# A change to a kernel

A Trainium2 kernel in Tile. Each change is traced through the code before it is run; then its result is given, and at the end why.

## The inputs

From the reference program:

~~~python
D_MODEL = 1024
BATCH = 1
SEQ = 512
DEPTH = 1
CONV_CH = D_MODEL // 2
CONV_WIDTH = 31
N_HEADS = 8
HEAD_DIM = 64
ATTN_WIDTH = N_HEADS * HEAD_DIM
D_FF = ((8 * D_MODEL // 3 + 255) // 256) * 256
Q_BLOCK = 128
EPS = 1e-6
COL_SIZES = (2 * CONV_CH,
             ATTN_WIDTH,
             ATTN_WIDTH,
             ATTN_WIDTH,
             N_HEADS,
             D_MODEL,
             D_MODEL)
IN_COLS = sum(COL_SIZES)
COL_SPLITS = tuple(int(s) for s in np.cumsum(COL_SIZES)[:-1])
kernel_name = "hybrid_conformer_conv_fox_attention_swiglu"
_drawn_inputs = setup_inputs
def setup_inputs(seed: int = 0) -> dict:
    key = jax.random.key(seed)
    ks = jax.random.split(key, 20)
    f32 = jnp.float32
    def nrm(k, shape, fan_in):
        return jax.random.normal(k, shape, f32) * fan_in ** -0.5
    def gain(k, shape):
        return 1.0 + 0.02 * jax.random.normal(k, shape, f32)
    return {
        "x": jax.random.normal(ks[0], (BATCH, SEQ, D_MODEL), f32),
        "g_mix": gain(ks[1], (DEPTH, D_MODEL)),
        "w_in": nrm(ks[2], (DEPTH, D_MODEL, IN_COLS), D_MODEL),
        "b_forget": jax.random.uniform(ks[3], (DEPTH, N_HEADS), f32, 2.0, 5.0),
        "w_dw": nrm(ks[4], (DEPTH, CONV_WIDTH, CONV_CH), CONV_WIDTH),
        "b_dw": 0.02 * jax.random.normal(ks[5], (DEPTH, CONV_CH), f32),
        "g_conv_ln": gain(ks[6], (DEPTH, CONV_CH)),
        "b_conv_ln": 0.02 * jax.random.normal(ks[7], (DEPTH, CONV_CH), f32),
        "w_conv_out": nrm(ks[8], (DEPTH, CONV_CH, D_MODEL), CONV_CH),
        "g_q": gain(ks[9], (DEPTH, HEAD_DIM)),
        "g_k": gain(ks[10], (DEPTH, HEAD_DIM)),
        "w_attn_out": nrm(ks[11], (DEPTH, ATTN_WIDTH, D_MODEL), ATTN_WIDTH),
        "w_out": nrm(ks[12], (DEPTH, D_MODEL, D_MODEL), D_MODEL),
        "g_ffn": gain(ks[13], (DEPTH, D_MODEL)),
        "w_ffn_in": nrm(ks[14], (DEPTH, D_MODEL, 2 * D_FF), D_MODEL),
        "w_ffn_out": nrm(ks[15], (DEPTH, D_FF, D_MODEL), D_FF),
    }
def setup_inputs(seed=0):
    import zlib
    import numpy as np
    out = dict(_drawn_inputs(seed))
    spreads = {}
    factors = {'g_mix': 5.522,
     'b_dw': 10.492,
     'g_conv_ln': 20.209,
     'b_conv_ln': 48.698,
     'g_q': 8.0,
     'g_k': 8.0,
     'g_ffn': 10.351}
    for name, (base, spread) in spreads.items():
        noise = np.random.default_rng([zlib.crc32(name.encode()), seed]).standard_normal(out[name].shape)
        drawn = base * np.exp(spread * noise) if base else spread * noise
        out[name] = __import__('jax').numpy.asarray(drawn.astype(out[name].dtype))
    for name, factor in factors.items():
        out[name] = (out[name] * factor).astype(out[name].dtype)
    return out
~~~

## The kernel

This version passes the check below. Parts that the changes do not touch are left out, as marked.

~~~python
from contextlib import ExitStack, contextmanager
import concourse.bass as bass
import concourse.tile as tile
from concourse import mybir
from concourse._compat import with_exitstack
from concourse.masks import make_causal_mask, make_identity, make_upper_triangular
F32 = mybir.dt.float32
F32R = mybir.dt.float32r
BF16 = mybir.dt.bfloat16
AF = mybir.ActivationFunctionType
ALU = mybir.AluOpType
AX = mybir.AxisListType
P = 128
S = 512
NT = S // P
D = 1024
KT = D // P
CC = 512
NJ = CC // P
CW = 31
H = 8
HD = 64
AW = H * HD
DFF = 2816
NF = DFF // P
EPS = 1e-6
NEG = -1e30
A1, A2, Q0, K0, V0, GA0, GB0 = 0, 512, 1024, 1536, 2048, 2568, 3592
@with_exitstack
def hybrid_layer(ctx, tc, x, g_mix, w_in, b_forget, w_dw, b_dw, g_ln, b_ln, w_conv_out,
                 g_q, g_k, w_attn_out, w_out, g_ffn, w_ffn_in, w_ffn_out, out):
    nc = tc.nc
    A, G = nc.scalar, nc.gpsimd
    x, out = x[0], out[0]
    w_in, w_conv_out, w_attn_out = w_in[0], w_conv_out[0], w_attn_out[0]
    w_out, w_ffn_in, w_ffn_out = w_out[0], w_ffn_in[0], w_ffn_out[0]
    keep = ctx.enter_context(tc.tile_pool(name="keep", bufs=1))
    wp = ctx.enter_context(tc.tile_pool(name="wp", bufs=2))
    big = ctx.enter_context(tc.tile_pool(name="big", bufs=1))
    sm = ctx.enter_context(tc.tile_pool(name="sm", bufs=4))
    ps = ctx.enter_context(tc.tile_pool(name="ps", bufs=4, space=bass.MemoryType.PSUM))
    side = tc.alloc_tile_pool(name="side", bufs=1, side="right", reuse_waits="tile")
    ctx.enter_context(tc.manual_schedule())
    def acc(n=512):
        return ps.tile([P, n], F32, tag="acc", name="acc")
    def mx(n=512):
        return ps.tile([P, n], F32, tag="mx", name="mx")
    def slot(dt=F32, name="s2"):
        return big.tile([P, 542], dt, tag="s2", bufs=26, name=name)
    def g8(dt=F32, name="g8"):
        return side.tile([P, 4, 512], dt, tag="g8", bufs=5, name=name)
    def x4(dt=F32, name="x4"):
        return big.tile([P, D], dt, tag="x4", bufs=4, name=name)
    def wk(dt=F32, name="wk"):
        return big.tile([P, 512], dt, tag="wk", bufs=4, name=name)
    def split(hi, lo, src):
        A.copy(hi, src)
        V.tensor_tensor(lo, src, hi.bitcast(F32), op=ALU.subtract)
    class Line:
        now = 0
        threads = []
# ... lines 62 to 65 left out
        def pe_adds(cls, ns):
            cls.pe += ns
            while cls.filler and cls.ve <= cls.pe - cls.margin:
                ve = cls.ve
                if next(cls.filler, True):
                    cls.filler = None
                cls.ve += min(ve - cls.pe, 0)
        @classmethod
        def ve_adds(cls, ns):
            cls.ve = max(cls.ve, cls.pe) + ns
        @classmethod
        def spawn(cls, gen, delay=0, order=0):
            th = [cls.now + delay, gen, order]
            cls.threads.append(th)
            return th
        @classmethod
        def step(cls, th):
            try:
                th[0] = cls.now + next(th[1])
            except StopIteration:
                cls.threads.remove(th)
        @classmethod
        def tick(cls):
            cls.now += 1
            for th in sorted(cls.threads, key=lambda th: th[2]):
                while th in cls.threads and th[0] <= cls.now:
                    cls.step(th)
        @classmethod
        def join(cls, *ths):
            for th in ths:
                while th in cls.threads:
                    cls.pe = max(cls.pe, cls.ve)
                    cls.step(th)
    class Clocked:
        def __init__(self, engine, adds):
            self.engine, self.adds = engine, adds
        def __getattr__(self, name):
            f = getattr(self.engine, name)
            def call(out, *args, **kw):
                n = 1
                for d in out.shape[1:]:
                    n *= d
                self.adds(name, n, args)
                return f(out, *args, **kw)
            return call
    def v_adds(name, n, args):
        if name in ("tensor_reduce", "bn_stats"):
            n = 512
        Line.ve_adds((66 + n * (8 if name == "reciprocal" else 1)) / 0.96 + 20)
    def t_adds(name, n, args):
        if name == "transpose":
            Line.pe_adds(56 if args[0].dtype == F32R else 107)
        else:
            Line.pe_adds(max(n / 2.4, 107) if args[0].dtype == F32R else n / 0.6)
    V, T = Clocked(nc.vector, v_adds), Clocked(nc.tensor, t_adds)
    plan = []
    def add_group(w, kt, nk, c0, n, pair=None):
        first = len(plan)
        for k0 in range(0, kt, nk):
            plan.append(dict(w=w, k0=k0, nk=nk, c0=c0, n=n, pair=pair))
        return range(first, len(plan))
    ga1 = [add_group(w_in, KT, 4, A1 + j * P, P, A2 + j * P) for j in range(2)]
    ga2 = add_group(w_in, KT, 2, A1 + 256, 256, A2 + 256)
    gq = add_group(w_in, KT, 2, Q0, 512)
# ... lines 130 to 132 left out
    gg = [add_group(w_in, KT, 2, (GA0, GB0)[wh] + g * 512, 512) for wh, g in order_g]
    gya = [add_group(w_attn_out, 4, 2, g * 512, 512) for g in range(2)]
    gyc = [add_group(w_conv_out, 4, 2, g * 512, 512) for g in range(2)]
    go = [add_group(w_out, KT, 2, c * 512, 512) for c in range(2)]
    RAW = 3
    by_dma = [*range(gq[0], gg[0][0]), *range(gg[1][0], gg[-1][-1] + 1)]
    loaded, ready = [], []
    def halves(d):
        return [(0, d["c0"])] + ([(d["n"], d["pair"])] if d["pair"] is not None else [])
    def w_rows(d, c0):
        rows = d["w"][d["k0"] * P:(d["k0"] + d["nk"]) * P, :].rearrange("(k p) c -> p k c", p=P)
        return rows[:, :, c0:c0 + d["n"]]
    def load(i):
        while len(loaded) <= min(i, len(plan) - 1):
            d = plan[len(loaded)]
            n = d["n"]
            cols = n * (1 if d["pair"] is None else 2)
            raw = wp.tile([P, d["nk"], cols], F32, tag="raw", bufs=RAW, name="wraw")
            for at, c0 in halves(d):
                nc.sync.dma_start(raw[:, :, at:at + n], w_rows(d, c0))
            loaded.append(raw)
    def prepare(i):
        while len(ready) <= min(i, len(plan) - 1):
# ... lines 156 to 158 left out
            hi = wp.tile(list(raw.shape), F32R, tag="whi", bufs=3, name="whi")
            lo = wp.tile(list(raw.shape), F32R, tag="wlo", bufs=3, name="wlo")
# ... lines 161 to 169 left out
    def chunk(i):
        prepare(i + 2)
        load(i + 2 + RAW)
        d = plan[i]
        return ready[i][0], ready[i][1], d["k0"], d["nk"]
    def mm3(o, l_hi, l_lo, r_hi, r_lo, first, last):
        T.matmul(o, l_hi, r_hi, start=first, stop=False)
        T.matmul(o, l_hi, r_lo, start=False, stop=False)
        T.matmul(o, l_lo, r_hi, start=False, stop=last)
    def t_block(o, ch, col, r_of, k_end, passes=(0, 1, 2), by_k=True):
        hi, lo, k0, nk = ch
        if by_k and passes == (0, 1, 2):
            order = [(kk, p) for kk in range(nk) for p in passes]
        else:
            order = [(kk, p) for p in passes for kk in range(nk)]
        for kk, p in order:
            T.matmul(o, (hi, hi, lo)[p][:, kk, col:col + P], r_of(k0 + kk)[p == 1],
                     start=k0 + kk == 0 and p == 0, stop=k0 + kk == k_end and p == 2)
    def t_group(group, cols, r_of, done, before=None):
        bank = [acc() for _ in cols]
        k_end = plan[group[-1]]["k0"] + plan[group[-1]]["nk"] - 1
        for i in group:
            ch = chunk(i)
            if before:
                before(i)
            for s, col in enumerate(cols):
                t_block(bank[s], ch, col, r_of, k_end)
                if i == group[-1]:
                    done(s, bank)
                Line.tick()
    def n_group(group, l_of, done, tail=1, accs=acc):
        n = plan[group[0]]["n"]
        bank = [accs(n) for _ in range(NT)]
        k_end = plan[group[-1]]["k0"] + plan[group[-1]]["nk"] - 1
        def one(ch, t):
            hi, lo, k0, nk = ch
            for kk in range(nk):
                l_hi, l_lo = l_of(k0 + kk, t)
                mm3(bank[t], l_hi, l_lo, hi[:, kk, :], lo[:, kk, :], k0 + kk == 0, k0 + kk == k_end)
        body, last = group[:len(group) - tail], group[len(group) - tail:]
        for i in body:
            ch = chunk(i)
            for t in range(NT):
                one(ch, t)
                Line.tick()
        prepare(last[0] + 2)
        load(last[0] + 2 + RAW)
        chs = [ready[i] + (plan[i]["k0"], plan[i]["nk"]) for i in last]
        todo = [(t, ch) for t in range(NT) for ch in chs]
        for t, ch in todo:
            one(ch, t)
            if t == NT - 1 and (tail == 1 or ch is not chs[-1]):
                prepare(last[0] + 3 + [c is ch for c in chs].index(True))
            if ch is chs[-1]:
                done(t, bank[t])
            Line.tick()
    def gain_row(g, queue):
        rows = [slot(name="grow")[0:1, :512] for _ in range(2)]
        for c, r_ in enumerate(rows):
            queue.dma_start(r_, g[:, c * 512:(c + 1) * 512])
        return rows
    def gain_bcast(row, bank):
        res = []
        for c in range(2):
            b_ = bank()
            T.matmul(b_, onesr.bitcast(F32)[0:1, :], row[c], start=True, stop=True)
            res.append(b_)
        return res
    row = gain_row(g_mix, nc.sync)
    onesr = keep.tile([P, P], F32R, name="onesr")
    V.memset(onesr.bitcast(F32), 1.0)
    ident = keep.tile([P, P], F32, name="ident")
    make_identity(nc, ident)
    nhalf = keep.tile([P, 32], F32, name="nhalf")
    V.memset(nhalf, -0.5)
    xt = [x4(name=f"x{t}") for t in range(NT)]
    def load_x(t):
        for c in (0, 512):
            nc.sync.dma_start(xt[t][:, c:c + 512], x[t * P:(t + 1) * P, c:c + 512])
# ... lines 249 to 255 left out
    hT_hi = side.tile([P, KT, S], F32R, name="hT_hi")
    hT_lo = side.tile([P, KT, S], F32R, name="hT_lo")
    def rstd(ss, scale, n=1):
        ms = sm.tile([P, n], F32, tag=f"ms{n}", bufs=4 if n == 1 else 2, name="ms")
        V.tensor_scalar(ms, ss, scale, EPS, op0=ALU.mult, op1=ALU.add)
        return power(ms, n)
    def power(ms, n=1):
        r = sm.tile([P, n], F32, tag=f"rs{n}", bufs=4 if n == 1 else 2, name="rs")
        G.tensor_tensor(r, ms, nhalf[:, :n], op=ALU.pow)
        return r
    def half(tl, c):
        return tl[:, c * 512:c * 512 + 512]
    def mean_sq(dst, tl, c):
        junk = wk(BF16, name="junk")
        A.activation(junk, half(tl, c), AF.Square, scale=D ** -0.5, accum_out=dst[:, c:c + 1])
    def rstd2(ms2):
        ms = sm.tile([P, 1], F32, tag="ms1", name="ms")
        V.scalar_tensor_tensor(ms, ms2[:, 0:1], EPS, ms2[:, 1:2], op0=ALU.add, op1=ALU.add)
        return power(ms)
    def x_stats(t):
        ms2 = sm.tile([P, 2], F32, tag="ms2", name="ms2")
        for c in range(2):
            mean_sq(ms2, xt[t], c)
        return rstd2(ms2)
    def transpose4(src):
        pt = mx()
        for k in range(4):
            T.transpose(pt[:, k * P:(k + 1) * P], src[:, k * P:(k + 1) * P], ident)
        return pt
    def to_hT(t, c, pt, hi, lo):
        split(hi[:, c * 4:c * 4 + 4, t * P:(t + 1) * P], lo[:, c * 4:c * 4 + 4, t * P:(t + 1) * P],
              pt.rearrange("p (k c) -> p k c", c=P))
    def x_scale(t, c, inv):
        V.scalar_tensor_tensor(half(xt[t], c), half(xt[t], c), inv, g_ps[c], op0=ALU.mult, op1=ALU.mult)
    def x_rest(t):
        for c in range(2):
            x_scale(t, c, inv[t])
        yield 3
        for c in range(2):
            to_hT(t, c, transpose4(half(xt[t], c)), hT_hi, hT_lo)
    apad = [None] * NJ
    def conv_in(j, p1, p2, c0=0, n=S):
        sg = wk(name="sg")
        A.activation(sg[:, :n], p2, AF.Sigmoid)
        V.tensor_tensor(apad[j][:, 30 + c0:30 + c0 + n], p1, sg[:, :n], op=ALU.mult)
    for j in range(NJ):
        apad[j] = slot(name=f"apad{j}")
        G.memset(apad[j][:, :30], 0.0)
    def first_pairs(groups, r_hi, r_lo, late, done, early=None):
        (a0, a1), (b0, b1) = groups
        def ahead(i):
            prepare(i)
            load(i + RAW)
        ahead(a0)
        banks = {}
# ... lines 311 to 336 left out
    inv = [x_stats(0), None, None, None]
    x_scale(0, 0, inv[0])
    pt0 = [transpose4(half(xt[0], 0))]
    inv[1] = x_stats(1)
# ... lines 341 to 349 left out
    def x_second():
        pt = transpose4(half(xt[1], 1))
        prepare(1)
        ms2 = sm.tile([P, 2], F32, tag="ms2", name="ms2")
        mean_sq(ms2, xt[2], 0)
        to_hT(1, 1, pt, hT_hi, hT_lo)
        mean_sq(ms2, xt[2], 1)
        inv[2] = rstd2(ms2)
        inv[3] = x_stats(3)
# ... lines 359 to 361 left out
    identr = side.tile([P, P], F32R, name="identr")
    A.copy(identr, ident)
    prm_n = big.tile([34, CC], F32, tag="wk", bufs=4, name="prm_n")
# ... lines 365 to 368 left out
    gqk = side.tile([P, 2, HD], F32, name="gqk")
    G.dma_start(gqk[:, 0, :], g_q.broadcast_to([P, HD]))
    G.dma_start(gqk[:, 1, :], g_k.broadcast_to([P, HD]))
    bf = side.tile([P, H], F32, name="bf")
    G.dma_start(bf, b_forget.broadcast_to([P, H]))
    tri = big.tile([P, P], F32, tag="wk", bufs=4, name="tri")
    make_upper_triangular(nc, tri, 1.0, diag=True)
    mask = side.tile([P, S], F32, name="mask")
    G.memset(mask, 0.0)
    make_causal_mask(nc, mask[:, 384:512], NEG)
    trir = side.tile([P, P], F32R, name="trir")
    prm = side.tile([P, NJ, 34], F32, name="prm")
# ... lines 381 to 390 left out
    def conv():
        for js in ((0, 1), (2, 3)):
            for tap in range(CW):
                for j in js:
                    yield False
                    if tap == 0:
                        V.tensor_scalar(cv[j][:, :S], apad[j][:, 0:S], prm[:, j, 0:1], prm[:, j, CW:CW + 1],
                                        op0=ALU.mult, op1=ALU.add)
                    else:
                        V.scalar_tensor_tensor(cv[j][:, :S], apad[j][:, tap:tap + S], prm[:, j, tap:tap + 1],
                                               cv[j][:, :S], op0=ALU.mult, op1=ALU.add)
    Line.filler = conv()
    def conv_done(s, bank):
        if s % 2:
            conv_in(2 + s // 2, bank[s - 1], bank[s])
    t_group(ga2, [0, 256, 128, 384], h_r, conv_done)
    def qk_done(dst):
        def done(t, b):
            A.copy(dst[:, t, :], b)
        return done
    def qk_norm(dst, gain):
        ssh = sm.tile([P, NT * H], F32, tag="ssh", bufs=2, name="ssh")
# ... lines 413 to 417 left out
        inv = rstd(ssh, 1.0 / HD, NT * H)
# ... lines 419 to 433 left out
    fz = side.tile([P, NT, H], F32, name="fz")
    def v_done(g):
        def done(t, b):
            raw = wk(name="v")
            n = 256 + H * g
            A.copy(raw[:, :n], b[:, :n])
            if g == 1:
                V.tensor_tensor(fz[:, t, :], raw[:, 256:256 + H], bf, op=ALU.add)
            src = raw[:, :256].rearrange("p (q b d) -> p q b d", b=2, d=HD)
            for odd in range(2):
                A.copy(v4(t, g)[:, :, odd, odd, :], src[:, :, odd, :])
            for odd in range(2):
                G.tensor_tensor(v4(t, g)[:, :, odd, 1 - odd, :], src[:, :, odd, :],
                                v4(t, g)[:, :, odd, odd, :].bitcast(F32), op=ALU.subtract)
        return done
    c_q = side.tile([P, NT, H, 2], F32R, name="c_q")
    c_k = side.tile([P, NT, H, 2], F32R, name="c_k")
# ... lines 451 to 453 left out
        az, e, t1, t2, sr, lf, pre, c_n = (part(scr, i) for i in range(8))
        V.tensor_scalar(az, fz, -1.0, None, op0=ALU.mult)
        V.tensor_tensor(az, az, fz, op=ALU.max)
        A.activation(e, az, AF.Exp, scale=-1.0)
        yield 2
        V.tensor_scalar(az, fz, 0.0, None, op0=ALU.min)
        V.tensor_scalar(t1, e, 2.0, None, op0=ALU.add)
        V.reciprocal(t1, t1)
        V.tensor_tensor(t1, t1, e, op=ALU.mult)
        V.tensor_tensor(t2, t1, t1, op=ALU.mult)
# ... lines 464 to 466 left out
        V.scalar_tensor_tensor(sr, sr, 1.0, t1, op0=ALU.add, op1=ALU.mult)
# ... lines 468 to 477 left out
        T.matmul(co, trir, fl2(lf_hi), start=True, stop=False)
        T.matmul(co, trir, fl2(lf_lo), start=False, stop=False)
        T.matmul(co, onesr, fl2(pr_hi), start=False, stop=False)
        T.matmul(co, onesr, fl2(pr_lo), start=False, stop=True)
# ... lines 482 to 488 left out
    for i in range(2):
        a_ = side.tile([P, NT, 196], F32R, name=f"sq{i}")
        b_ = side.tile([P, NT, 132], F32R, name=f"sk{i}")
# ... lines 492 to 495 left out
    OT = [None] * 4
    def h_split(h):
        hs = slice(h * HD, (h + 1) * HD)
        sq, sk = sq_t[h % 2], sk_t[h % 2]
        A.copy(sk[:, :, 64:128], kn[:, :, hs])
        A.copy(sq[:, :, 0:64], qn[:, :, hs])
        A.copy(sq[:, :, 64:128], sq[:, :, 0:64].bitcast(F32))
        G.tensor_tensor(sk[:, :, 0:64], kn[:, :, hs], sk[:, :, 64:128].bitcast(F32), op=ALU.subtract)
        G.tensor_tensor(sq[:, :, 128:192], qn[:, :, hs], sq[:, :, 0:64].bitcast(F32), op=ALU.subtract)
    def h_aug(h):
        G.tensor_copy(sq_t[h % 2][:, :, 192:194], c_q[:, :, h, :].bitcast(F32))
        G.tensor_copy(sk_t[h % 2][:, :, 130:132], c_k[:, :, h, :].bitcast(F32))
    def h_tr(src, c0, n, copy):
        pt = mx()
        for t in range(NT):
            T.transpose(pt[:n, t * P:(t + 1) * P].bitcast(F32R), src[:, t, c0:c0 + n], identr)
        o = slot(F32R, "qkt")
        copy(o[:n, :S], pt[:n, :])
        return o
    where = {0: (0, 0), 1: (1, 0), 2: (2, 0), 3: (2, 256)}
    def h_scores(ops):
        k1, q1, k2, q2 = ops
        banks = {3: mx(), 2: mx(), 1: mx()}
        banks[0] = banks[2]
# ... lines 520 to 530 left out
        for i in (3, 2, 1, 0):
            n = (i + 1) * P
            pr = wk(name="p")
            nm = sm.tile([P, 1], F32, tag="nm", name="nm")
            V.tensor_tensor_reduce(pr[:, :n], sp[i], mask[:, 512 - n:], -1.0, 3.0e38,
                                   op0=ALU.add, op1=ALU.min, accum_out=nm)
            rsum = sm.tile([P, 1], F32, tag="rsum", name="rsum")
# ... lines 538 to 540 left out
        for i in (3, 2, 1, 0):
            n = (i + 1) * P
            rinv = sm.tile([P, 1], F32, tag="rinv", name="rinv")
# ... lines 544 to 547 left out
        banks = {}
# ... lines 549 to 559 left out
    def h_out(h, banks):
        pv = mx()
        todo = [(kb, 0) for kb in range(NT)] + [(kb, 1) for kb in reversed(range(NT))]
# ... lines 563 to 569 left out
        if h % 2 == 0:
            OT[h // 2] = big.tile([P, 2, S], F32R, tag="x4", bufs=4, name="OT")
        rs = slice((h % 2) * HD, (h % 2 + 1) * HD)
        rl = slice((1 - h % 2) * HD, (2 - h % 2) * HD)
        o_ = wk(name="o")
# ... lines 575 to 578 left out
    def h_operands(h):
        sq, sk = sq_t[h % 2], sk_t[h % 2]
        k1 = h_tr(sk, 0, 128, A.copy)
        q1 = h_tr(sq, 0, 128, V.tensor_copy)
        yield 1
        k2 = h_tr(sk, 64, 68, A.copy)
        q2 = h_tr(sq, 128, 68, A.copy)
        if h + 1 < H:
            h_split(h + 1)
            h_aug(h + 1)
        return k1, q1, k2, q2
    def attention():
        while any(th in Line.threads for th in (qn_th, kn_th, fg_th)):
# ... lines 592 to 612 left out
    for (wh, g), grp in zip(order_g, gg):
# ... lines 614 to 616 left out
    aT = []
    def gate_sigmoid(wh):
        for g in range(2):
            for s in range(4):
                A.activation(gate[wh, g][:, s, :], gate[wh, g][:, s, :], AF.Sigmoid)
                yield s % 2
    def conv_norm():
        lnt = []
        def normalise(t):
            pt, mv, r = lnt[t]
            ln = slot(name="ln")[:, :S]
            V.tensor_scalar(ln, pt, mv[:, 0:1], r, op0=ALU.subtract, op1=ALU.mult)
            lnt[t] = ln
        for t in range(NT):
# ... lines 631 to 633 left out
            st = sm.tile([P, 6], F32, tag="bst", name="bst")
            V.bn_stats(st, pt)
            mv = sm.tile([P, 2], F32, tag="mv", name="mv")
# ... lines 637 to 654 left out
    Line.filler = None
    sig_th = Line.spawn(gate_sigmoid(1))
    def ya_done(g):
        def done(s, bank):
            V.tensor_tensor(gate[1, g][:, s, :], bank[s], gate[1, g][:, s, :], op=ALU.mult)
        return done
    merged, m_ths = [], []
    def m_split(g, s, hi, lo):
        A.copy(hi[:, :S], gate[0, g][:, s, :])
        yield 1 + g
        V.tensor_tensor(lo[:, :S], gate[0, g][:, s, :], hi[:, :S].bitcast(F32), op=ALU.subtract)
    def yc_done(g):
        def done(s, bank):
            V.tensor_tensor(gate[0, g][:, s, :], bank[s], gate[0, g][:, s, :], op=ALU.mult)
            (V if g else G).tensor_tensor(gate[0, g][:, s, :], gate[0, g][:, s, :], gate[1, g][:, s, :], op=ALU.add)
            hi, lo = slot(F32R, "mhi"), slot(F32R, "mlo")
            merged.append((hi, lo))
            m_ths.append(Line.spawn(m_split(g, s, hi, lo), 1 - g))
        return done
# ... lines 674 to 684 left out
    x1 = []
# ... lines 686 to 689 left out
    g_bc2 = []
    ms2 = [sm.tile([P, 2], F32, tag="ms2", name="ms2") for _ in range(NT)]
    norm_th = [None] * NT
    def o_done(c):
        def done(t, b):
            V.tensor_tensor(half(x1[t], c), half(x1[t], c), b, op=ALU.add)
            mean_sq(ms2[t], x1[t], c)
            if c == 0 and t == 2:
                Line.spawn(gain2(), 4)
            if c == 1:
                norm_th[t] = Line.spawn(norm2(t), 1, order=-t)
        return done
    def gain2():
        for b_ in gain_bcast(row, mx):
            g_bc2.append(slot(name="gffn")[:, :S])
            A.copy(g_bc2[-1], b_)
        yield 0
# ... lines 707 to 710 left out
    side = tc.alloc_tile_pool(name="ffn", bufs=1, side="right", reuse_waits="tile")
    KH = KT // 2
    def rw8(shape, dt=F32, name="rw8"):
        return side.tile(shape, dt, tag="rw8", bufs=4, name=name)
    raws = {}
    def ffn_load(f):
        raw = rw8([P, 2, KT, P], name="wf")
        for u in range(2):
            c0 = u * DFF + f * P
            nc.sync.dma_start(raw[:, u], w_ffn_in[:, c0:c0 + P].rearrange("(k p) c -> p k c", p=P))
        raws[f] = raw
    bop = {q: [side.tile([P, KH, 256], F32R, name=f"b{q}{w}") for w in "hl"] for q in range(7)}
    B11, B21, B22, T1, T2, T3, T4 = range(7)
    hr = [rw8([P, 2, KH, 256], name="hr") for _ in range(2)]
    ffn_load(0)
    ffn_load(1)
    def norm2(t):
        inv = rstd2(ms2[t])
        yield 1
        hh = [wk(name="h2"), wk(name="h2")]
        for c in range(2):
            V.scalar_tensor_tensor(hh[c], half(x1[t], c), inv, g_bc2[c], op0=ALU.mult, op1=ALU.mult)
        th, pos = divmod(t, 2)
        cs = slice(pos * P, pos * P + P)
        for c in range(2):
            yield 2
            pt = transpose4(hh[c]).rearrange("p (k c) -> p k c", c=P)
            q = {(0, 0): B11, (1, 0): B21, (1, 1): B22}.get((c, th))
            if q is None:
                A.copy(hr[th][:, c, :, cs], pt)
            else:
                hi, lo = bop[q]
                split(hi[:, :, cs], lo[:, :, cs], pt)
                A.copy(hr[th][:, c, :, cs], pt)
        if th:
            b11, b21, b12, b22 = (hr[w][:, c, :, cs] for w, c in ((0, 0), (0, 1), (1, 0), (1, 1)))
            t1, t2, t3, t4 = (slot(name="tq")[:, :S].rearrange("p (k c) -> p k c", c=P) for _ in range(4))
            V.tensor_tensor(t1, b12, b11, op=ALU.subtract)
            V.tensor_tensor(t2, b22, t1, op=ALU.subtract)
            G.tensor_tensor(t3, b22, b12, op=ALU.subtract)
            for q, tq in ((T2, t2), (T1, t1)):
                split(bop[q][0][:, :, cs], bop[q][1][:, :, cs], tq)
            V.tensor_tensor(t4, b21, t2, op=ALU.subtract)
            yield 1
            for q, tq in ((T3, t3), (T4, t4)):
                split(bop[q][0][:, :, cs], bop[q][1][:, :, cs], tq)
    seq = [(f, p) for p in (1, 2) for f in (0, 1)]
    for a in range(0, NF, 2):
        nxt = [a + 2, a + 3] if a + 2 < NF else []
        for p, fs in ((6, (a, a + 1)), (5, (a, a + 1)), (7, (a, a + 1)), (1, nxt), (4, (a, a + 1)),
                      (3, (a, a + 1)), (2, nxt)):
            seq += [(f, p) for f in fs]
    B_OF = {1: B11, 2: B21, 3: B22, 4: T4, 5: T1, 6: T2, 7: T3}
    NS = len(seq)
    sums, ops_ = {}, {}
    def quarter(f, r, c):
        return raws[f][:, r, c * KH:(c + 1) * KH, :]
    def first_sum(f):
        sums[f, 5] = s1 = slot(name="ws")[:, :S].rearrange("p (k c) -> p k c", c=P)
        G.tensor_tensor(s1, quarter(f, 1, 0), quarter(f, 1, 1), op=ALU.add)
    def w_sum(n):
        f, p = seq[n]
        tmp = lambda: slot(name="ws")[:, :S].rearrange("p (k c) -> p k c", c=P)
        if p == 4 and f + 2 < NF:
            first_sum(f + 2)
        elif p == 6:
            sums[f, 6] = s2 = tmp()
            V.tensor_tensor(s2, sums[f, 5], quarter(f, 0, 0), op=ALU.subtract)
        elif p == 5:
            sums[f, 7] = s3 = quarter(f, 1, 0)
            G.tensor_tensor(s3, quarter(f, 0, 0), s3, op=ALU.subtract)
        elif p == 7:
            sums[f, 3] = s4 = quarter(f, 0, 1)
            V.tensor_tensor(s4, s4, sums[f, 6], op=ALU.subtract)
    def w_src(f, p):
        return {1: lambda: quarter(f, 0, 0), 2: lambda: quarter(f, 0, 1), 4: lambda: quarter(f, 1, 1)}.get(
            p, lambda: sums[f, p])()
    op_n = [0]
    def w_hi(n):
        f, p = seq[n]
        if n < 4:
            o = [slot(F32R, "wo")[:, :S].rearrange("p (k c) -> p k c", c=P) for _ in range(2)]
        else:
            tag = ("raw", "whi", "wlo")[op_n[0] % 3]
            op_n[0] += 1
            o_ = wp.tile([P, 2, KH, P], F32R, tag=tag, bufs=3, name="wo")
            o = [o_[:, 0], o_[:, 1]]
        ops_[n] = o
        A.copy(o[0], w_src(f, p))
    def w_lo(n):
        f, p = seq[n]
        hi, lo = ops_[n]
        (G if p in (3, 7) else V).tensor_tensor(lo, w_src(f, p), hi.bitcast(F32), op=ALU.subtract)
        if p == 3 and f + 4 < NF:
            ffn_load(f + 4)
    act = [None] * NF
    X, Y, Z, ct = {}, {}, {}, {}
    def product(n):
        f, p = seq[n]
        hi, lo = ops_.pop(n)
        bh, bl = bop[B_OF[p]]
        if p == 1:
            X[f] = acc(256)
        elif p == 2:
            Z[f] = mx(256)
        elif p == 5:
            Y[f] = mx(256)
        o = Z[f] if p == 2 else Y[f] if p in (3, 5) else X[f]
        for w in range(3):
            for k in range(KH):
                T.matmul(o, (hi, hi, lo)[w][:, k, :], (bh, bl, bh)[w][:, k, :],
                         start=p in (1, 2, 5) and w + k == 0, stop=w == 2 and k == KH - 1,
                         skip_group_check=p not in (1, 2, 5))
    def pair_tile(key, f):
        if f % 2 == 0:
            ct[key] = wk(name="ct")
        return ct[key][:, (f % 2) * 256:(f % 2) * 256 + 256]
    c11, c12, c22 = {}, {}, {}
    def combine(n):
        f, p = seq[n]
        if p == 1:
            c11[f] = pair_tile("c11", f)
            A.copy(c11[f], X[f])
        elif p == 2:
            V.tensor_tensor(c11[f], Z[f], c11[f], op=ALU.add)
            A.activation(c11[f], c11[f], AF.Silu)
        elif p == 6:
            c12[f] = pair_tile("c12", f)
            A.copy(c12[f], X[f])
        elif p == 7:
            c22[f] = pair_tile("c22", f)
            A.copy(c22[f], X[f])
            V.tensor_tensor(c22[f], Y[f], c22[f], op=ALU.add)
        elif p == 4:
            act[f] = slot(name="act")[:, :S]
            V.tensor_tensor(act[f][:, :256], c11[f], X[f], op=ALU.mult)
        elif p == 3:
            V.tensor_tensor(c12[f], Y[f], c12[f], op=ALU.add)
            A.activation(c12[f], c12[f], AF.Silu)
            G.tensor_tensor(act[f][:, 256:], c12[f], c22[f], op=ALU.mult)
    done_ = dict(s=0, h=0, l=0)
    LEAD = dict(s=10, h=6, l=5)
    def prep_to(n):
        for key, fn in (("s", w_sum), ("h", w_hi), ("l", w_lo)):
            while done_[key] <= min(n + LEAD[key], NS - 1) and (n >= 4 or seq[done_[key]][0] < 2):
                fn(done_[key])
                done_[key] += 1
    def prep_first():
        yield 0
        for n in range(4):
            if n < 2:
                first_sum(n)
            w_hi(n)
            w_lo(n)
            yield 2
        done_.update(s=4, h=4, l=4)
    down, acts = {}, {}
    def down_load(k):
        raw = wp.tile([P, D], F32, tag="raw", bufs=3, name="wd")
        nc.sync.dma_start(raw, w_ffn_out[k * P:(k + 1) * P, :])
        down[k] = [raw]
    def down_split(k):
        raw, = down[k]
        hi = wp.tile([P, D], F32R, tag="whi", bufs=3, name="wdh")
        lo = wp.tile([P, D], F32R, tag="wlo", bufs=3, name="wdl")
        split(hi, lo, raw)
        down[k] = hi, lo
    def act_split(k):
        a_ = rw8([P, 2, S], F32R, name="a2")
        split(a_[:, 0], a_[:, 1], act[k])
        acts[k] = a_
    first_ths = Line.spawn(prep_first(), 2)
    n_group(go[1], m_l, o_done(1), tail=3)
    Line.join(first_ths, norm_th[0], norm_th[1])
    for n in range(NS):
        if n == 4:
            Line.join(norm_th[2], norm_th[3])
            ffn_load(2)
            ffn_load(3)
        prep_to(n)
        if n >= NS - 4:
            i = n - NS + 4
            if i < 2:
                down_load(i)
            else:
                down_split(i - 2)
                act_split(i - 2)
        product(n)
        combine(n)
        if n < 4:
            Line.tick()
            Line.tick()
    banks = [(acc, acc, mx, mx)[i % 4]() for i in range(8)]
    for k in range(NF):
        for i in range(k + 1, min(k + 3, NF)):
            if i not in down:
                down_load(i)
        if k + 1 < NF and len(down[k + 1]) == 1:
            down_split(k + 1)
            act_split(k + 1)
        hi, lo = down[k]
        for i in range(8):
            t, c = divmod(i, 2)
            ts, cs = slice(t * P, (t + 1) * P), slice(c * 512, (c + 1) * 512)
            mm3(banks[i], acts[k][:, 0, ts], acts[k][:, 1, ts], hi[:, cs], lo[:, cs], k == 0, k == NF - 1)
            if k == NF - 1:
                V.tensor_tensor(x1[t][:, cs], x1[t][:, cs], banks[i], op=ALU.add)
                nc.sync.dma_start(out[t * P:(t + 1) * P, cs], x1[t][:, cs])
    side.release()
_INS = ["x", "g_mix", "w_in", "b_forget", "w_dw", "b_dw", "g_conv_ln", "b_conv_ln", "w_conv_out",
        "g_q", "g_k", "w_attn_out", "w_out", "g_ffn", "w_ffn_in", "w_ffn_out"]
_OUTS = [((1, 512, 1024), "float32")]
def kernel(**inputs):
# ... lines 924 to 927 left out
    arrays, args = {}, []
    for name in _INS:
        a = _np.ascontiguousarray(inputs[name])
        arrays[f"in_{name}_dram"] = a
        args.append(nc.dram_tensor(f"in_{name}_dram", a.shape, mybir.dt.from_np(a.dtype), kind="ExternalInput").ap())
    for i, (shape, dtype) in enumerate(_OUTS):
        dt = mybir.dt.from_np(_np.dtype(dtype))
        args.append(nc.dram_tensor(f"out_{i}_dram", shape, dt, kind="ExternalOutput").ap())
# ... lines 936 to 940 left out
~~~

## The check

Each version is built for the chip and then run in the instruction-level simulator with its race detector on. The run must end, and the outputs must be finite and agree with the reference within bounds. A version can fail by a data race, a semaphore race, a deadlock, NaN or inf, wrong values, a read of memory that it has not written, or a refusal by the build. The simulator fills memory that was never written with NaN and refuses most reads of bytes that still belong to an earlier tile. Tile gives a tile its slot at its first write; tiles of one tag take their slots in the order in which the code first writes them, while other ready work may be reordered; a deadlock over slots is found when the kernel is built.

## Change 1, to the kernel above

~~~diff
--- before.py
+++ after.py
@@ -135,7 +135,7 @@
     gyc = [add_group(w_conv_out, 4, 2, g * 512, 512) for g in range(2)]
     go = [add_group(w_out, KT, 2, c * 512, 512) for c in range(2)]
     RAW = 3
-    by_dma = [*range(gq[0], gg[0][0]), *range(gg[1][0], gg[-1][-1] + 1)]
+    by_dma = range(ga2[0], len(plan))
     loaded, ready = [], []
     def halves(d):
         return [(0, d["c0"])] + ([(d["n"], d["pair"])] if d["pair"] is not None else [])
@@ -710,209 +710,263 @@
     side.release()
     side = tc.alloc_tile_pool(name="ffn", bufs=1, side="right", reuse_waits="tile")
     KH = KT // 2
-    def rw8(shape, dt=F32, name="rw8"):
-        return side.tile(shape, dt, tag="rw8", bufs=4, name=name)
-    raws = {}
-    def ffn_load(f):
-        raw = rw8([P, 2, KT, P], name="wf")
-        for u in range(2):
-            c0 = u * DFF + f * P
-            nc.sync.dma_start(raw[:, u], w_ffn_in[:, c0:c0 + P].rearrange("(k p) c -> p k c", p=P))
-        raws[f] = raw
-    bop = {q: [side.tile([P, KH, 256], F32R, name=f"b{q}{w}") for w in "hl"] for q in range(7)}
+    NP = NF // 2
+    def f4(dt=F32, name="f4"):
+        return side.tile([P, KH, 256], dt, tag="f4", bufs=22, name=name)
+    op_n = [0]
+    def wp4(dt=F32R, name="wo"):
+        tag = ("raw", "whi", "wlo")[op_n[0] % 3]
+        op_n[0] += 1
+        return wp.tile([P, KH, 256], dt, tag=tag, bufs=3, name=name)
+    def w_quarter(m, u, c):
+        c0 = u * DFF + m * 256
+        return w_ffn_in[c * 512:(c + 1) * 512, c0:c0 + 256].rearrange("(k p) c -> p k c", p=P)
+    WHERE = {"A11": (0, 0), "A12": (0, 1), "A21": (1, 0), "A22": (1, 1)}
+    wq = {}
+    def f_load(m, key):
+        if m >= NP:
+            return
+        wq[m, key] = t = f4(name="w" + key)
+        nc.sync.dma_start(t, w_quarter(m, *WHERE["A21" if key == "S1" else key]))
+        if key == "S1":
+            G.dma_start(t, w_quarter(m, 1, 1), accum_op=ALU.add)
+    def f_sum(m, key):
+        a, b, = {"S2": ("S1", "A11"), "S3": ("A11", "A21"), "S4": ("A12", "A11")}[key]
+        o = {"S2": "A11", "S3": "A21", "S4": "A12"}[key]
+        V.tensor_tensor(wq[m, o], wq[m, a], wq[m, b], op=ALU.subtract)
+    SRC = {1: "A11", 2: "A12", 3: "A12", 4: "A22", 5: "S1", 6: "A11", 7: "A21"}
+    ops_ = {}
+    def w_neg(m, p, alloc=wp4):
+        lo = alloc(F32R, "wl")
+        ops_[m, p] = [None, lo]
+        A.activation(lo, wq[m, SRC[p]], AF.Copy, scale=-1.0)
+        G.dma_start(lo, w_quarter(m, *WHERE[SRC[p]]), accum_op=ALU.add)
+    def w_hi(m, p, alloc=wp4):
+        src = wq[m, SRC[p]]
+        if p == 4:
+            hi = src.bitcast(F32R)
+        else:
+            hi = alloc(F32R, "wh")
+        A.copy(hi, src)
+        if p in (1, 2, 4):
+            ops_[m, p][0] = hi
+        else:
+            ops_[m, p] = [hi, src.bitcast(F32R)]
+    def w_lo(m, p):
+        hi, lo = ops_[m, p]
+        V.tensor_tensor(lo, lo.bitcast(F32), hi.bitcast(F32), op=ALU.subtract)
+    seq = [(0, 1), (0, 2), (1, 1), (1, 2),
+           (0, 5), (0, 6), (1, 5), (0, 7), (1, 6), (0, 4), (1, 7), (0, 3), (2, 1), (1, 4), (2, 2), (1, 3)]
+    for m in range(2, NP):
+        seq += [s_ for s_ in ((m, 5), (m, 6), (m + 1, 1), (m, 7), (m + 1, 2), (m, 4), (m, 3)) if s_[0] < NP]
+    at = {s_: n for n, s_ in enumerate(seq)}
+    NS = len(seq)
+    todo = [[] for _ in range(NS)]
+    def plan_for(m, p, lead, fn, *args):
+        if (m, p) in at:
+            todo[max(at[m, p] - lead, 0)].append((fn, args))
     B11, B21, B22, T1, T2, T3, T4 = range(7)
-    hr = [rw8([P, 2, KH, 256], name="hr") for _ in range(2)]
-    ffn_load(0)
-    ffn_load(1)
+    B_OF = {1: B11, 2: B21, 3: B22, 4: T4, 5: T1, 6: T2, 7: T3}
+    bop = {}
+    def b_op(q):
+        if q not in bop:
+            bop[q] = f4(F32R, "bh"), f4(F32R, "bl")
+        return bop[q]
+    for key in ("A11", "A12", "S1", "A21", "A22"):
+        f_load(0, key)
+        if key[:2] == "A1":
+            f_load(1, key)
+    def k4(t):
+        return t[:, :S].rearrange("p (k c) -> p k c", c=P)
+    h_raw = {}
     def norm2(t):
         inv = rstd2(ms2[t])
         yield 1
         hh = [wk(name="h2"), wk(name="h2")]
-        for c in range(2):
-            V.scalar_tensor_tensor(hh[c], half(x1[t], c), inv, g_bc2[c], op0=ALU.mult, op1=ALU.mult)
         th, pos = divmod(t, 2)
         cs = slice(pos * P, pos * P + P)
-        for c in range(2):
-            yield 2
-            pt = transpose4(hh[c]).rearrange("p (k c) -> p k c", c=P)
-            q = {(0, 0): B11, (1, 0): B21, (1, 1): B22}.get((c, th))
-            if q is None:
-                A.copy(hr[th][:, c, :, cs], pt)
-            else:
-                hi, lo = bop[q]
-                split(hi[:, :, cs], lo[:, :, cs], pt)
-                A.copy(hr[th][:, c, :, cs], pt)
-        if th:
-            b11, b21, b12, b22 = (hr[w][:, c, :, cs] for w, c in ((0, 0), (0, 1), (1, 0), (1, 1)))
-            t1, t2, t3, t4 = (slot(name="tq")[:, :S].rearrange("p (k c) -> p k c", c=P) for _ in range(4))
-            V.tensor_tensor(t1, b12, b11, op=ALU.subtract)
-            V.tensor_tensor(t2, b22, t1, op=ALU.subtract)
-            G.tensor_tensor(t3, b22, b12, op=ALU.subtract)
-            for q, tq in ((T2, t2), (T1, t1)):
-                split(bop[q][0][:, :, cs], bop[q][1][:, :, cs], tq)
-            V.tensor_tensor(t4, b21, t2, op=ALU.subtract)
-            yield 1
-            for q, tq in ((T3, t3), (T4, t4)):
-                split(bop[q][0][:, :, cs], bop[q][1][:, :, cs], tq)
-    seq = [(f, p) for p in (1, 2) for f in (0, 1)]
-    for a in range(0, NF, 2):
-        nxt = [a + 2, a + 3] if a + 2 < NF else []
-        for p, fs in ((6, (a, a + 1)), (5, (a, a + 1)), (7, (a, a + 1)), (1, nxt), (4, (a, a + 1)),
-                      (3, (a, a + 1)), (2, nxt)):
-            seq += [(f, p) for f in fs]
-    B_OF = {1: B11, 2: B21, 3: B22, 4: T4, 5: T1, 6: T2, 7: T3}
-    NS = len(seq)
-    sums, ops_ = {}, {}
-    def quarter(f, r, c):
-        return raws[f][:, r, c * KH:(c + 1) * KH, :]
-    def first_sum(f):
-        sums[f, 5] = s1 = slot(name="ws")[:, :S].rearrange("p (k c) -> p k c", c=P)
-        G.tensor_tensor(s1, quarter(f, 1, 0), quarter(f, 1, 1), op=ALU.add)
-    def w_sum(n):
-        f, p = seq[n]
-        tmp = lambda: slot(name="ws")[:, :S].rearrange("p (k c) -> p k c", c=P)
-        if p == 4 and f + 2 < NF:
-            first_sum(f + 2)
+        def scale(c):
+            V.scalar_tensor_tensor(hh[c], half(x1[t], c), inv, g_bc2[c], op0=ALU.mult, op1=ALU.mult)
+        def turn(c):
+            pt = transpose4(hh[c])
+            h_raw[t, c] = k4(slot(name="hr"))
+            A.copy(h_raw[t, c], k4(pt))
+        def t_split(q, src):
+            split(b_op(q)[0][:, :, cs], b_op(q)[1][:, :, cs], src)
+        def sub(o, a, b):
+            V.tensor_tensor(o, a, b, op=ALU.subtract)
+        scale(0)
+        scale(1)
+        if th == 0:
+            for c, q in ((0, B11), (1, B21)):
+                yield 2
+                turn(c)
+                t_split(q, h_raw[t, c])
+            return
+        yield 1000
+        turn(0)
+        t1 = h_raw[t - 2, 0]
+        sub(t1, h_raw[t, 0], t1)
+        t_split(T1, t1)
+        yield 1000
+        turn(1)
+        yield 1000
+        b22 = h_raw[t, 1]
+        t2, t3, t4 = k4(slot(name="t2")), h_raw[t, 0], h_raw[t - 2, 1]
+        sub(t2, b22, t1)
+        t_split(T2, t2)
+        yield 1000
+        sub(t3, b22, t3)
+        t_split(T3, t3)
+        yield 1000
+        sub(t4, t4, t2)
+        t_split(T4, t4)
+        yield 1000
+        t_split(B22, b22)
+    act = [None] * NF
+    X, Y, Z = {}, {}, {}
+    def product(m, p):
+        hi, lo = ops_.pop((m, p))
+        bh, bl = bop[B_OF[p]]
+        new = p in (1, 2, 5)
+        if p == 1:
+            X[m] = acc()
+        elif p == 2:
+            Z[m] = mx()
+        elif p == 5:
+            Y[m] = mx()
+        o = Z[m] if p == 2 else Y[m] if p in (3, 5) else X[m]
+        for f in range(2):
+            fs = slice(f * P, f * P + P)
+            for w in range(3):
+                for k in range(KH):
+                    first = new and f + w + k == 0
+                    T.matmul(o[:, f * 256:f * 256 + 256], (hi, hi, lo)[w][:, k, fs], (bh, bl, bh)[w][:, k, :],
+                             start=first, stop=w == 2 and k == KH - 1, skip_group_check=not (new and f == 0))
+    c11, c12, c22 = {}, {}, {}
+    def combine(m, p):
+        if p == 1:
+            c11[m] = wk(name="c11")
+            A.copy(c11[m], X[m])
+        elif p == 2:
+            V.tensor_tensor(c11[m], Z[m], c11[m], op=ALU.add)
+            A.activation(c11[m], c11[m], AF.Silu)
         elif p == 6:
-            sums[f, 6] = s2 = tmp()
-            V.tensor_tensor(s2, sums[f, 5], quarter(f, 0, 0), op=ALU.subtract)
-        elif p == 5:
-            sums[f, 7] = s3 = quarter(f, 1, 0)
-            G.tensor_tensor(s3, quarter(f, 0, 0), s3, op=ALU.subtract)
+            c12[m] = wk(name="c12")
+            A.copy(c12[m], X[m])
         elif p == 7:
-            sums[f, 3] = s4 = quarter(f, 0, 1)
-            V.tensor_tensor(s4, s4, sums[f, 6], op=ALU.subtract)
-    def w_src(f, p):
-        return {1: lambda: quarter(f, 0, 0), 2: lambda: quarter(f, 0, 1), 4: lambda: quarter(f, 1, 1)}.get(
-            p, lambda: sums[f, p])()
-    op_n = [0]
-    def w_hi(n):
-        f, p = seq[n]
-        if n < 4:
-            o = [slot(F32R, "wo")[:, :S].rearrange("p (k c) -> p k c", c=P) for _ in range(2)]
-        else:
-            tag = ("raw", "whi", "wlo")[op_n[0] % 3]
-            op_n[0] += 1
-            o_ = wp.tile([P, 2, KH, P], F32R, tag=tag, bufs=3, name="wo")
-            o = [o_[:, 0], o_[:, 1]]
-        ops_[n] = o
-        A.copy(o[0], w_src(f, p))
-    def w_lo(n):
-        f, p = seq[n]
-        hi, lo = ops_[n]
-        (G if p in (3, 7) else V).tensor_tensor(lo, w_src(f, p), hi.bitcast(F32), op=ALU.subtract)
-        if p == 3 and f + 4 < NF:
-            ffn_load(f + 4)
-    act = [None] * NF
-    X, Y, Z, ct = {}, {}, {}, {}
-    def product(n):
-        f, p = seq[n]
-        hi, lo = ops_.pop(n)
-        bh, bl = bop[B_OF[p]]
-        if p == 1:
-            X[f] = acc(256)
-        elif p == 2:
-            Z[f] = mx(256)
-        elif p == 5:
-            Y[f] = mx(256)
-        o = Z[f] if p == 2 else Y[f] if p in (3, 5) else X[f]
-        for w in range(3):
-            for k in range(KH):
-                T.matmul(o, (hi, hi, lo)[w][:, k, :], (bh, bl, bh)[w][:, k, :],
-                         start=p in (1, 2, 5) and w + k == 0, stop=w == 2 and k == KH - 1,
-                         skip_group_check=p not in (1, 2, 5))
-    def pair_tile(key, f):
-        if f % 2 == 0:
-            ct[key] = wk(name="ct")
-        return ct[key][:, (f % 2) * 256:(f % 2) * 256 + 256]
-    c11, c12, c22 = {}, {}, {}
-    def combine(n):
-        f, p = seq[n]
-        if p == 1:
-            c11[f] = pair_tile("c11", f)
-            A.copy(c11[f], X[f])
-        elif p == 2:
-            V.tensor_tensor(c11[f], Z[f], c11[f], op=ALU.add)
-            A.activation(c11[f], c11[f], AF.Silu)
-        elif p == 6:
-            c12[f] = pair_tile("c12", f)
-            A.copy(c12[f], X[f])
-        elif p == 7:
-            c22[f] = pair_tile("c22", f)
-            A.copy(c22[f], X[f])
-            V.tensor_tensor(c22[f], Y[f], c22[f], op=ALU.add)
+            c22[m] = slot(name="c22")[:, :S]
+            A.copy(c22[m], X[m])
+            V.tensor_tensor(c22[m], Y[m], c22[m], op=ALU.add)
         elif p == 4:
-            act[f] = slot(name="act")[:, :S]
-            V.tensor_tensor(act[f][:, :256], c11[f], X[f], op=ALU.mult)
+            for i in range(2):
+                act[2 * m + i] = slot(name="act")[:, :S]
+                hs = slice(i * 256, i * 256 + 256)
+                V.tensor_tensor(act[2 * m + i][:, :256], c11[m][:, hs], X[m][:, hs], op=ALU.mult)
         elif p == 3:
-            V.tensor_tensor(c12[f], Y[f], c12[f], op=ALU.add)
-            A.activation(c12[f], c12[f], AF.Silu)
-            G.tensor_tensor(act[f][:, 256:], c12[f], c22[f], op=ALU.mult)
-    done_ = dict(s=0, h=0, l=0)
-    LEAD = dict(s=10, h=6, l=5)
-    def prep_to(n):
-        for key, fn in (("s", w_sum), ("h", w_hi), ("l", w_lo)):
-            while done_[key] <= min(n + LEAD[key], NS - 1) and (n >= 4 or seq[done_[key]][0] < 2):
-                fn(done_[key])
-                done_[key] += 1
+            V.tensor_tensor(c12[m], Y[m], c12[m], op=ALU.add)
+            A.activation(c12[m], c12[m], AF.Silu)
+            for i in range(2):
+                hs = slice(i * 256, i * 256 + 256)
+                V.tensor_tensor(act[2 * m + i][:, 256:], c12[m][:, hs], c22[m][:, hs], op=ALU.mult)
     def prep_first():
         yield 0
-        for n in range(4):
-            if n < 2:
-                first_sum(n)
-            w_hi(n)
-            w_lo(n)
-            yield 2
-        done_.update(s=4, h=4, l=4)
+        w_neg(0, 1), w_hi(0, 1)
+        yield 2
+        w_neg(0, 2, f4), w_hi(0, 2, f4)
+        yield 2
+        w_neg(1, 1, f4), w_hi(1, 1, f4)
+        f_sum(0, "S3")
+        yield 2
+        f_sum(0, "S2")
+        w_neg(1, 2, f4), w_hi(1, 2, f4)
+        yield 1
+        f_sum(0, "S4")
+        w_hi(0, 5), w_lo(0, 5)
+        yield 1
+        f_load(1, "S1")
+        f_load(1, "A21")
+    def one(n):
+        product(*seq[n])
+        combine(*seq[n])
     down, acts = {}, {}
+    def d_rows(k):
+        return w_ffn_out[k * P:(k + 1) * P, :]
     def down_load(k):
-        raw = wp.tile([P, D], F32, tag="raw", bufs=3, name="wd")
-        nc.sync.dma_start(raw, w_ffn_out[k * P:(k + 1) * P, :])
-        down[k] = [raw]
+        if k < NF:
+            raw = wp.tile([P, D], F32, tag="raw", bufs=3, name="wd")
+            nc.sync.dma_start(raw, d_rows(k))
+            down[k] = raw
     def down_split(k):
-        raw, = down[k]
-        hi = wp.tile([P, D], F32R, tag="whi", bufs=3, name="wdh")
-        lo = wp.tile([P, D], F32R, tag="wlo", bufs=3, name="wdl")
-        split(hi, lo, raw)
-        down[k] = hi, lo
+        if k < NF:
+            raw = down[k]
+            hi = wp.tile([P, D], F32R, tag="whi", bufs=3, name="wdh")
+            lo = wp.tile([P, D], F32R, tag="wlo", bufs=3, name="wdl")
+            A.activation(lo, raw, AF.Copy, scale=-1.0)
+            G.dma_start(lo, d_rows(k), accum_op=ALU.add)
+            A.copy(hi, raw)
+            down[k] = hi, lo
     def act_split(k):
-        a_ = rw8([P, 2, S], F32R, name="a2")
-        split(a_[:, 0], a_[:, 1], act[k])
-        acts[k] = a_
-    first_ths = Line.spawn(prep_first(), 2)
+        if k < NF:
+            hi, lo = f4(F32R, "ah"), f4(F32R, "al")
+            hi, lo = (t.rearrange("p k c -> p (k c)")[:, :S] for t in (hi, lo))
+            split(hi, lo, act[k])
+            acts[k] = hi, lo
+    for m in range(NP):
+        if m > 1:
+            for p in (1, 2):
+                plan_for(m, p, 5, w_neg, m, p)
+                plan_for(m, p, 3, w_hi, m, p)
+        plan_for(m, 4, 5, w_neg, m, 4)
+        plan_for(m, 4, 3, w_hi, m, 4)
+        if m > 0:
+            plan_for(m, 5, 4, f_sum, m, "S3")
+            plan_for(m, 5, 3, f_sum, m, "S2")
+            plan_for(m, 5, 3, f_sum, m, "S4")
+        for p in (5, 6, 7, 3):
+            if (m, p) != (0, 5):
+                plan_for(m, p, 3, w_hi, m, p)
+                plan_for(m, p, 3, w_lo, m, p)
+    after = {}
+    for m in range(NP):
+        after[m, 5] = (m + 1, "A22")
+        after[m, 6] = (m + 2, "A11")
+        after[m, 7] = (m + 2, "A12")
+        after[m, 4] = (m + 2, "S1")
+        after[m, 3] = (m + 2, "A21")
+    first_th = Line.spawn(prep_first(), 1)
     n_group(go[1], m_l, o_done(1), tail=3)
-    Line.join(first_ths, norm_th[0], norm_th[1])
+    Line.join(first_th, norm_th[0], norm_th[1])
+    n2, n3 = (lambda: Line.step(norm_th[2])), (lambda: Line.step(norm_th[3]))
+    tokens = {0: (n2,), 1: (n2,), 2: (n3, n3, n2), 3: (n3, n2), 4: (n3, n2), 5: (n3, n2), 6: (n3,)}
     for n in range(NS):
-        if n == 4:
-            Line.join(norm_th[2], norm_th[3])
-            ffn_load(2)
-            ffn_load(3)
-        prep_to(n)
+        for th in tokens.get(n, ()):
+            if th is n2 and norm_th[2] in Line.threads or th is n3 and norm_th[3] in Line.threads:
+                th()
+        for fn, args in todo[n]:
+            fn(*args)
+        one(n)
+        if seq[n] in after:
+            f_load(*after[seq[n]])
         if n >= NS - 4:
             i = n - NS + 4
-            if i < 2:
+            if i < 3:
                 down_load(i)
-            else:
-                down_split(i - 2)
+            if i > 0:
+                down_split(i - 1)
+            if i > 1:
                 act_split(i - 2)
-        product(n)
-        combine(n)
-        if n < 4:
-            Line.tick()
-            Line.tick()
     banks = [(acc, acc, mx, mx)[i % 4]() for i in range(8)]
     for k in range(NF):
-        for i in range(k + 1, min(k + 3, NF)):
-            if i not in down:
-                down_load(i)
-        if k + 1 < NF and len(down[k + 1]) == 1:
-            down_split(k + 1)
-            act_split(k + 1)
+        down_load(k + 3)
+        if k > 0:
+            down_split(k + 2)
+        act_split(k + 2)
         hi, lo = down[k]
         for i in range(8):
             t, c = divmod(i, 2)
             ts, cs = slice(t * P, (t + 1) * P), slice(c * 512, (c + 1) * 512)
-            mm3(banks[i], acts[k][:, 0, ts], acts[k][:, 1, ts], hi[:, cs], lo[:, cs], k == 0, k == NF - 1)
+            mm3(banks[i], acts[k][0][:, ts], acts[k][1][:, ts], hi[:, cs], lo[:, cs], k == 0, k == NF - 1)
             if k == NF - 1:
                 V.tensor_tensor(x1[t][:, cs], x1[t][:, cs], banks[i], op=ALU.add)
                 nc.sync.dma_start(out[t * P:(t + 1) * P, cs], x1[t][:, cs])
~~~

### Trace

1. Hunks in order.
- `by_dma` now covers `ga2[0]` to the end of `plan`, adding `ga2`, `gg[0]`, `gya`, `gyc`, `go`.
- Tag `rw8` and 14 fixed `bop` tiles become tag `f4` (22 × 4 KiB). `wp4` cycles tags `raw`, `whi`, `wlo`.
- `f_load`, `f_sum`, `w_neg`, `w_hi`, `w_lo`: quarter loads, in-place sums, GpSimd accumulate DMAs.
- New `seq` over 11 pairs, `todo`, lazy `b_op`, seven first loads.
- `norm2` for t = 2, 3 parks at `yield 1000` and is stepped by `tokens`.
- `product` and `combine` use whole banks, two halves each; `c22` moves to `s2`.
- `prep_first` takes `wp4` and `f4` tiles and is spawned with delay 1.
- `down_split` uses an accumulate DMA, `act_split` uses `f4`, and the down loop has new leads.

2. Space. The old `ffn` pool held 4 × 8 + 14 × 4 = 88 KiB. The new one holds 22 × 4 = 88 KiB. A `wp4` tile is 4 KiB, no larger than the chunk tiles. Nothing grows.

3. Legality. The new accumulate DMAs are all `G.dma_start`, some with float32r destinations. The Trainium skill ("DMA: Bandwidth & Descriptors") states that accumulate and cast belong to the GpSimd queue, so the engine is right. Each destination is first written by a tracked instruction on the same tile. The branch of `prepare` that uses `by_dma` is left out.

4. Are the in-place sums taken in a valid order?
- m = 0 in `prep_first`: `w_hi(0,1)`, `w_hi(0,2)`, then S3 = A11 − A21, S2 = S1 − A11 into the A11 tile, S4 = A12 − S2, and only then `w_lo(0,5)` overwrites S1.
- m = 2: positions are (2,1) = 12, (2,2) = 14, (2,5) = 16, (2,6) = 17. `w_hi` runs at 9 and 11, S3 at 12, S2 and S4 at 13, `w_lo(2,5)` later in `todo[13]`, `w_lo(2,6)` at 14.
- Loads for m = 2: A11 after n = 5 (read at 7), A12 after 7 (read at 9), A21 after 11 (read at 12).
The algebra matches the old sums, and every load precedes its first read.

5. PSUM halves. `first = new and f + w + k == 0` gives one start per bank. The Trainium skill ("PSUM — Partial Sum Buffer") states that this clears the bits of the whole bank, so the first matmul of f = 1 overwrites its columns and later ones add. At most X[m], X[m+1] are live in `acc`; Y, Z and the transposes stay within four `mx` banks.

6. Does the `whi` tile of `prep_first` fit beside `go[1]`? `go[1]` has 8/2 = 4 chunks, c0 to c3. With `tail=3` the body is c0 and `last` is c1, c2, c3.
- `chunk(c0)` calls `prepare(i + 2)`, so c0, c1, c2 hold the three slots of `hi = wp.tile(..., tag="whi", bufs=3)`. The earlier `prepare(last[0] + 3 ...)` of a one-chunk tail in `go[0]` also stops at c2.
- Tick 1 follows `one(c0, 0)`. `first_th` is due, `yield 0` leaves it due, and the `while` in `tick` steps it again: `w_neg(0, 1), w_hi(0, 1)`.
- `op_n` = 0 gives tag `raw` to `wl`; `op_n` = 1 gives tag `whi` to `wh`. This tile is written before c3's `hi` in code order, so it takes the slot c0 frees.
- After the body, `prepare(last[0] + 2)` asks for a `whi` slot for c3. The holders are c1, c2 and `wh(0,1)`.

7. Who can free one? `todo = [(t, ch) for t ... for ch in chs]` puts the TensorE work in the order (0,c1), (0,c2), (0,c3), (1,c1) … (3,c1). c1 is last read at (3,c1), c2 at (3,c2), both behind (0,c3), which needs c3's `hi`. `wh(0,1)` is last read by `product(0,1)`, which needs B11 from `norm2(0)`, hence `o_done(1)` of t = 0, hence (0,c3). That third holder is stuck on every schedule. The first two are stuck while TensorE keeps the written order. The kernel enters `tc.manual_schedule()` and builds its order by hand through `Line`, and the Trainium skill ("TensorE: Matmul & The Clock Gate") states that matmuls start and finish in program order once queued. The cycle opens only if the scheduler lifts (1..3, c1) above (0,c3). The removed code took `slot(F32R, "wo")` for `n < 4`, so its prefetch requested no `whi` slot during this group. This is a slot cycle of the kind found at build time.

8. Is every `bop` half written? `norm_th[2]` is spawned at the ninth tail item and sees four ticks: `rstd2`, then `scale`, then the first `yield 1000`. Six `n2` steps at n = 0 to 5 give T1, `turn(1)`, T2, T3, T4, B22, which is complete.
`norm_th[3]` is spawned at the last tail item and sees one tick, which leaves it at `yield 1`. `Line.join(first_th, norm_th[0], norm_th[1])` steps only those three, and the new main loop has no `tick`. The six `n3` steps are then: `scale` and T1 (n = 2), `turn(1)` (3), T2 (4), T3 (5), T4 (6). Each precedes its first use (T1 at 4, T2 at 5, T3 at 7, T4 at 9). The seventh step, `t_split(B22, b22)`, is never taken. Columns 128:256 of both B22 tiles stay unwritten, and `product(0,3)` at n = 11 reads `bh[:, k, :]` over all 256 columns. That read would be refused in the simulator.

9. `f4` count. Seven loads, six operands, two more loads and B11, B21 make 19; T1 makes 21. At n = 5 there are 14 `bop` tiles and 9 weight tiles, 23 against 22. The low tile of B22 waits for `product(0,6)`, whose operands come from `todo[2]` and from T2 at n = 4, all written earlier. Later loads each wait for one or two products; (2,A21) waits for n = 13, whose operands were prepared by n = 10. No cycle forms here.

10. `wk` (4 slots): at n = 2 the live tiles are `c11[0]`, two `hh` of t = 3 and `c11[1]`; at n = 8 they are two `c11` and two `c12`. Both counts are 4.

11. Down loop. `down_load` covers 0 to 2 and then k + 3; `down_split` covers 0 to 2 and then k + 2 from k = 1; `act_split` covers 0, 1 and then k + 2. Every index up to 21 is made once. The `hi` of k + 2 follows the release of k − 1, which is earlier in code order.

12. Weighing. Two faults stand. The unwritten half of B22 (step 8) is certain on any schedule but is met only in the simulator, at n = 11. The `whi` cycle (steps 6 and 7) lies earlier in the program and is met at build time; it holds whenever TensorE keeps the hand-written order, which the printed lines are set up to keep. The forecast is a deadlock over `whi` slots at the build, with the read of unwritten B22 columns as the failure if the scheduler reorders around it.

Verdict before the run: it deadlocks (chance of passing: 2 in 100).

### Result

The version deadlocked.

~~~text
DeadlockException: Deadlock detected!
Tile whi_3557 (needed by I-3559, InstTensorCopy from kernel.py::161) is waiting for a slot of tag 'whi' (without tag= or offset=, a tile's tag is its name) of pool 'wp' (bufs=3); all of that tag's slots are held by wh_3524, whi_3446, whi_3484.
If the tiles on a line above must be live at the same time, raise bufs= for their tag or give some of them another tag.
  line 990, in kernel: with tile.TileContext(nc) as tc:
~~~

## Why change 1 failed

Another version passed the same check. Against the failing version (the hunks that bear on the fault; one other is left out):

~~~diff
--- before.py
+++ after.py
@@ -718,6 +718,8 @@
         tag = ("raw", "whi", "wlo")[op_n[0] % 3]
         op_n[0] += 1
         return wp.tile([P, KH, 256], dt, tag=tag, bufs=3, name=name)
+    def raw4(dt=F32R, name="wo"):
+        return wp.tile([P, KH, 256], dt, tag="raw", bufs=3, name=name)
     def w_quarter(m, u, c):
         c0 = u * DFF + m * 256
         return w_ffn_in[c * 512:(c + 1) * 512, c0:c0 + 256].rearrange("(k p) c -> p k c", p=P)
@@ -871,7 +867,7 @@
                 V.tensor_tensor(act[2 * m + i][:, 256:], c12[m][:, hs], c22[m][:, hs], op=ALU.mult)
     def prep_first():
         yield 0
-        w_neg(0, 1), w_hi(0, 1)
+        w_neg(0, 1, raw4), w_hi(0, 1, raw4)
         yield 2
         w_neg(0, 2, f4), w_hi(0, 2, f4)
         yield 2
@@ -882,7 +878,7 @@
         w_neg(1, 2, f4), w_hi(1, 2, f4)
         yield 1
         f_sum(0, "S4")
-        w_hi(0, 5), w_lo(0, 5)
+        w_hi(0, 5, raw4), w_lo(0, 5, f4)
         yield 1
         f_load(1, "S1")
         f_load(1, "A21")
@@ -916,38 +912,39 @@
         if m > 1:
             for p in (1, 2):
                 plan_for(m, p, 5, w_neg, m, p)
-                plan_for(m, p, 3, w_hi, m, p)
+                plan_for(m, p, 2, w_hi, m, p)
         plan_for(m, 4, 5, w_neg, m, 4)
-        plan_for(m, 4, 3, w_hi, m, 4)
+        plan_for(m, 4, 2, w_hi, m, 4)
         if m > 0:
             plan_for(m, 5, 4, f_sum, m, "S3")
             plan_for(m, 5, 3, f_sum, m, "S2")
             plan_for(m, 5, 3, f_sum, m, "S4")
         for p in (5, 6, 7, 3):
             if (m, p) != (0, 5):
-                plan_for(m, p, 3, w_hi, m, p)
-                plan_for(m, p, 3, w_lo, m, p)
+                plan_for(m, p, 2, w_hi, m, p)
+                plan_for(m, p, 2, w_lo, m, p)
     after = {}
     for m in range(NP):
-        after[m, 5] = (m + 1, "A22")
-        after[m, 6] = (m + 2, "A11")
-        after[m, 7] = (m + 2, "A12")
-        after[m, 4] = (m + 2, "S1")
-        after[m, 3] = (m + 2, "A21")
+        after[m, 5] = (m + 1, "A21" if m else "A22")
+        after[m, 6] = (m + 2, "A11") if m + 2 < NP else (m + 1, "A22")
+        after[m, 7 if m else 4] = (m + 2, "A12")
+        if 0 < m < NP - 2:
+            after[m, 4] = (m + 1, "A22")
+        after[m, 3] = (m + 2, "S1")
     first_th = Line.spawn(prep_first(), 1)
     n_group(go[1], m_l, o_done(1), tail=3)
     Line.join(first_th, norm_th[0], norm_th[1])
     n2, n3 = (lambda: Line.step(norm_th[2])), (lambda: Line.step(norm_th[3]))
-    tokens = {0: (n2,), 1: (n2,), 2: (n3, n3, n2), 3: (n3, n2), 4: (n3, n2), 5: (n3, n2), 6: (n3,)}
+    tokens = {0: (n2,), 1: (n2,), 2: (n3, n3, n2), 3: (n3, n2), 4: (n3, n2), 5: (n3,), 6: (n3, n2), 7: (n3,)}
     for n in range(NS):
         for th in tokens.get(n, ()):
             if th is n2 and norm_th[2] in Line.threads or th is n3 and norm_th[3] in Line.threads:
                 th()
         for fn, args in todo[n]:
             fn(*args)
+        if n + 2 < NS and seq[n + 2] in after:
+            f_load(*after[seq[n + 2]])
         one(n)
-        if seq[n] in after:
-            f_load(*after[seq[n]])
         if n >= NS - 4:
             i = n - NS + 4
             if i < 3:
~~~

The rule comes from the code and the message: tag `whi` has `bufs=3`, and its tiles take slots in written order.

`n_group(go[1], ..., tail=3)` has four chunks, c0 to c3. At the first tick, `prep_first` runs `w_neg(0, 1), w_hi(0, 1)`; `op_n` is 1 at the second allocation, so `wh` gets tag `whi` and takes the slot c0 frees. `prepare(last[0] + 2)` then needs a slot for c3. The message shows `whi_3557` waiting on `wh_3524`, `whi_3446` and `whi_3484`, that is, c3 waiting on `wh` of (0,1), c1 and c2, since c3 is the only chunk prepared after the first `wh`.

`todo` orders (0,c1), (0,c2), (0,c3), so the last reads of c1 and c2 stand behind (0,c3). `wh` is read by `product(0, 1)`, which needs `norm2(0)`, hence (0,c3). No holder can release. The earlier kernel had the same `tail=3` but took `slot(F32R, "wo")` for `n < 4`.

The passing version cures this: `w_neg(0, 1, raw4), w_hi(0, 1, raw4)` leaves `whi` to the chunks. `w_hi(0, 5, raw4)` takes tag `raw` for (0,5); in the failing version `op_n` = 2 put that tile on `wlo`, which would likely have closed a second cycle at tick 8 (not run).

The unwritten half of B22 is a real second fault (not run). The passing version does not have it: its `tokens` step `n3` seven times, not six.

On a chip. The build stops while the instructions are being ordered, so no program exists and nothing reaches a chip.

The trace in hindsight. Steps 6 and 7 decided it, with the right tag, holders and cycle. Step 10 counts one tile too many at n = 2: `turn(0)` of t = 3 last reads `hh[0]` before `c11[1]` is written, so three `wk` tiles are live at once, not four; its conclusion is unaffected. The message settles step 7's doubt: the build did not lift the later c1 and c2 matmuls above (0,c3). Step 6 rested partly on left-out lines, the body of `prepare` and the call for `go[0]`; the waiting `whi_3557` confirms it. Step 8's count of six `n3` steps against seven needed holds (not run). Step 9's "No cycle forms here" stays untested, since the build reported only `whi`. The trace did not follow `w_hi(0, 5)`, the third `wp4` allocation, onto tag `wlo` while c1, c2 and c3 hold its three slots.

To carry over. When a change lets prefetch code allocate from a tag that a running matmul group also uses, list in written order the tiles of that tag live at each allocation and compare with `bufs`. For each holder, check whether its last reader stands behind the instruction that needs the slot.
